# A change to a kernel

A Trainium2 kernel in raw Bass. Each change is traced through the code before it is run; then its result is given, and at the end why.

## The inputs

From the reference program:

~~~python
D_MODEL = 1024
BATCH = 1
SEQ = 256
DEPTH = 2
ROPE_THETA = 10000.0
NORM_EPS = 1e-6
QBLK = 128
NEG = -1e30
A_HEADS = 6
A_HEAD_DIM = 64
A_CONFIGS = ((128, 1), (512, 4), (2048, 16))
B_HEADS = 6
B_NOPE = 64
B_ROPE = 32
B_V = 64
B_Q_LORA = 384
B_KV_LORA = 128
C_HEADS = 4
C_QK = 32
C_V = 2 * C_QK
C_SUBLN_EPS = 1e-5
A_WIDTH = A_HEADS * A_HEAD_DIM
B_WIDTH = B_HEADS * B_V
C_WIDTH = C_HEADS * C_V
MIX_WIDTH = A_WIDTH + B_WIDTH + C_WIDTH
IN_SPLITS = (A_WIDTH, A_WIDTH, A_WIDTH,
             B_Q_LORA, B_KV_LORA, B_ROPE,
             C_HEADS * 2 * C_QK, C_HEADS * 2 * C_QK, C_WIDTH)
IN_COLS = int(sum(IN_SPLITS))
D_FF = 4 * D_MODEL
DEPTH_2 = 4
N_MIXERS = 3
N_RET = len(range(0, DEPTH_2, N_MIXERS))
N_CF = len(range(1, DEPTH_2, N_MIXERS))
N_SC = len(range(2, DEPTH_2, N_MIXERS))
RET_HEADS = 4
RET_DK = D_MODEL // RET_HEADS
RET_VDIM = 2 * D_MODEL
RET_DV = RET_VDIM // RET_HEADS
RET_CHUNK = 128
RET_IN = 2 * D_MODEL + 2 * RET_VDIM
ROPE_BASE = 10000.0
def setup_inputs(seed=0):
    out = dict(first_inputs(seed))
    for name, value in second_inputs(seed + 1).items():
        if name != "x":
            out[name + "_2"] = value
    return out
def setup_inputs(seed=0):
    import zlib
    import numpy as np
    out = dict(_drawn_inputs(seed))
    spreads = {}
    factors = {'mla_q_norm_g': 7.759,
     'mla_kv_norm_g': 3.167,
     'cf_b_pw1_2': 6.71,
     'cf_b_dw_2': 3.241,
     'cf_ln_b_2': 7.594,
     'cf_b_pw2_2': 4.181}
    for name, (base, spread) in spreads.items():
        noise = np.random.default_rng([zlib.crc32(name.encode()), seed]).standard_normal(out[name].shape)
        drawn = base * np.exp(spread * noise) if base else spread * noise
        out[name] = jnp.asarray(drawn.astype(out[name].dtype))
    for name, factor in factors.items():
        out[name] = (out[name] * factor).astype(out[name].dtype)
    return out
~~~

## The kernel

This version passes the check below. Parts that the changes do not touch are left out, as marked.

~~~python
from contextlib import ExitStack
import math
import concourse.bass as bass
from concourse import mybir
F32 = mybir.dt.float32
F32R = mybir.dt.float32r
I32 = mybir.dt.int32
ALU = mybir.AluOpType
ACT = mybir.ActivationFunctionType
AX = mybir.AxisListType
P = 128
D = 1024
S = 256
NT = S // P
# ... lines 15 to 31 left out
RH, RDK, RDV = 4, 256, 512
# ... lines 33 to 35 left out
RING = 4
Z_LEN, TAP_SETS = 284, 8
Z_ACT = ((0, 0), (1, 0), (2, 1), (3, 1), (0, 2), (1, 3))
AHEAD = 3
# ... lines 40 to 64 left out
MLP = "mlp1 mlpf mlp2"
POST = "mlp2 ret cf sc"
class Section:
    def __init__(self, index):
        self.kind, self.layer = SECTIONS[index]
# ... lines 70 to 72 left out
    def slot(self, c):
        return (self.tile0 + c) % RING
    def fill(self, c, i=0):
        return i + (self.tile0 + c) // RING
class Stage:
    def __init__(self, sem, incs):
        self.sem = sem
        self.base = [sum(incs.get(k, 0) for k, _ in SECTIONS[:i]) for i in range(len(SECTIONS) + 1)]
    def at(self, sec, n):
        v = n + self.base[sec.index]
        return max(v, 0) if isinstance(v, int) else v
class Chain:
    def __init__(self, eng, sem):
        self.eng, self.sem, self.n = eng, sem, 0
# ... lines 87 to 93 left out
def build(nc, a, out):
    ctx = ExitStack()
    with ctx:
# ... lines 97 to 106 left out
        u_h = sb("u_h", [P, 2, 2, S], F32R)
        u_l = sb("u_l", [P, 2, 2, S], F32R)
        arena = sb("arena", [P, 16384])
        ident = sb("ident", [P, P])
# ... lines 111 to 121 left out
        ps = ctx.enter_context(nc.psum_tensor("ps", [P, 8, 512], F32))
# ... lines 123 to 156 left out
        ry = region(8192, NT, 2048)
# ... lines 158 to 192 left out
        used = [sem(f"used{i}") for i in range(RING)]
# ... lines 194 to 207 left out
        evac_a = Stage(sem("evac_a"), {"attn": 5, "ret": 12})
        evac_v = Stage(sem("evac_v"), {"attn": 5, "ret": 8})
        feed_T = Stage(sem("feed_T"), {"attn": 4, "ret": 8, "cf": 4})
        feed_hi = Stage(sem("feed_hi"), {**times(16, MLP), "attn": 4, "ret": 8, "cf": 4, "sc": 4})
        feed_lo = Stage(sem("feed_lo"), {**times(16, MLP), "attn": 4, "ret": 8, "cf": 4, "sc": 4})
# ... lines 213 to 246 left out
        ret_scores = Stage(sem("ret_scores"), {"ret": RH})
        ret_decayed = Stage(sem("ret_decayed"), {"ret": RH})
        ret_pv = Stage(sem("ret_pv"), {"ret": RH})
        gn_var = Stage(sem("gn_var"), {"ret": RH, "cf": 2})
        gn_rs = Stage(sem("gn_rs"), {"ret": RH, "cf": 2})
        gn_shift = Stage(sem("gn_shift"), {"ret": RH, "cf": 2})
        y_normed = Stage(sem("y_normed"), {"ret": RH, "cf": 2})
        y_gated = Stage(sem("y_gated"), {"ret": RH})
# ... lines 255 to 265 left out
        gates_sb = Stage(sem("gates_sb"), {"sc": 8})
        z_done = Stage(sem("z_done"), {"sc": 4})
        y_ready = Stage(sem("y_ready"), {"sc": 4})
# ... lines 269 to 278 left out
        def gain(name, index, c):
            r = ROWS[name] + index
            return gcol[:, c, r:r + 1]
# ... lines 282 to 314 left out
        gn = a["ret_gn_g_2"].rearrange("l (h n) -> (l h) n", n=D)
# ... lines 316 to 373 left out
        def _(sp):
            def load(sec, c, view):
                slot = sec.slot(c)
                sp.wait_ge(lo_ready[slot], sec.fill(c))
# ... lines 378 to 391 left out
        def _(pe):
            def tile_ready(sec, c):
                slot = sec.slot(c)
                pe.wait_ge(lo_ready[slot], sec.fill(c) + 1)
                return slot
# ... lines 397 to 420 left out
            def first_group(prev, sec):
                for t in range(NT):
                    for h in range(2):
# ... lines 424 to 429 left out
                        if t == 1:
                            ins.then_inc(used[sec.slot(h)], 1)
                    if t == 0 and slow_feed(prev, sec):
                        feed_x(prev, sec, 1)
            def first_ups(prev, sec):
                for t in range(NT):
                    for j in range(2):
# ... lines 437 to 442 left out
                        if t == 1:
                            ins.then_inc(used[sec.slot(j)], 1)
# ... lines 445 to 456 left out
            def wide(sec, c, n, h, bank0):
                slot = tile_ready(sec, c)
                for kl in range(4):
                    kc = 4 * h + kl
                    for t in range(NT):
                        wsl = slice(kl * n, kl * n + n)
                        ins = three(ps[:, bank0 + t, 0:n], xT_h[:, kc, t * P:(t + 1) * P], xT_l[:, kc, t * P:(t + 1) * P],
                                    w_hi[:, slot, wsl], w_lo[:, slot, wsl], kc == 0, kc == KC - 1)
                ins.then_inc(used[slot], 1)
            def up(sec, bank, c, between=None):
# ... lines 467 to 474 left out
                ins.then_inc(used[slot], 1)
            def up_halves(sec, k, c, between=None):
                slot = tile_ready(sec, c)
                for f in range(2):
                    if f == 1 and between:
                        between()
                    bank = up_bank(k) + f
# ... lines 482 to 489 left out
                ins.then_inc(used[slot], 1)
            def down_part(slot, us, cc, t, h, start, stop):
                wsl = slice(cc * D + h * 512, cc * D + h * 512 + 512)
                return three(ps[:, 2 * t + h, :], u_h[:, us, cc, t * P:(t + 1) * P], u_l[:, us, cc, t * P:(t + 1) * P],
                             w_hi[:, slot, wsl], w_lo[:, slot, wsl], start, stop)
            def down(sec, k, c, first=False):
                pe.wait_ge(feed_lo.sem, feed_lo.at(sec, k + 1))
                slot = tile_ready(sec, c)
                for cc in range(2):
                    for t in range(NT):
                        for h in range(2):
                            ins = down_part(slot, k % 2, cc, t, h, first and cc == 0, False)
                ins.then_inc(used[slot], 1)
            def last_downs(sec, k, c, then):
                for t in range(NT):
                    for h in range(2):
                        for i in range(2):
                            if t == 0 and h == 0:
                                pe.wait_ge(feed_lo.sem, feed_lo.at(sec, k + i + 1))
                                tile_ready(sec, c + i)
                            slot = sec.slot(c + i)
                            down_part(slot, (k + i) % 2, 0, t, h, False, False)
                            ins = down_part(slot, (k + i) % 2, 1, t, h, False, i == 1)
                            if t == 1 and h == 1:
                                ins.then_inc(used[slot], 1)
                                if i == 0:
                                    then(False)
                        if not (t == 1 and h == 1):
                            ins.then_inc(acc_ready.sem, 1)
                then(True)
            def turn_step(sec, k, src, at):
# ... lines 521 to 524 left out
                ins.then_inc(feed_T.sem, 1)
            def out_steps(sec, n, tile0, src, ready, then, order=None):
                for k in range(n):
                    ready(k)
                    if k >= 2:
                        pe.wait_ge(feed_lo.sem, feed_lo.at(sec, k - 1))
                    turn_step(sec, k, src, order[k] if order else k)
                    if 1 <= k < n - 1:
                        down(sec, k - 1, tile0 + k - 1, first=k == 1)
                last_downs(sec, n - 2, tile0 + n - 2, then)
            def mlp(prev, sec, then):
# ... lines 536 to 539 left out
                for k in range(3, STEPS):
                    if k == 3:
                        pe.wait_ge(feed_lo.sem, feed_lo.at(sec, 2))
# ... lines 543 to 547 left out
            def attn(prev, sec, then):
# ... lines 549 to 555 left out
                def latents():
                    pe.wait_ge(evac_a.sem, evac_a.at(sec, 2))
                    pe.wait_ge(evac_v.sem, evac_v.at(sec, 2))
# ... lines 559 to 565 left out
                for p in range(1, 4):
                    if p >= 2:
                        pe.wait_ge(evac_a.sem, evac_a.at(sec, p - 1))
                        pe.wait_ge(evac_v.sem, evac_v.at(sec, p - 1))
# ... lines 570 to 586 left out
                ins.then_inc(used[slot], 1)
                pe.wait_ge(evac_a.sem, evac_a.at(sec, 3))
                pe.wait_ge(evac_v.sem, evac_v.at(sec, 3))
# ... lines 590 to 599 left out
                ins.then_inc(used[slot], 1)
# ... lines 601 to 603 left out
                for s in range(MAPS + 3):
                    if s == 2:
                        pe.wait_ge(evac_a.sem, evac_a.at(sec, 5))
                        pe.wait_ge(evac_v.sem, evac_v.at(sec, 5))
# ... lines 608 to 611 left out
                    if s < MAPS:
# ... lines 613 to 615 left out
                        for j, v in enumerate((q, k)):
                            for t in range(NT):
                                ins = pe.transpose(ps[0:d, 4 + m % 2, j * S + t * P:j * S + (t + 1) * P], v[:, t, :], ident[:])
# ... lines 619 to 628 left out
                    if 0 <= m < MAPS:
                        pe.wait_ge(probs_ready.sem, probs_ready.at(sec, m + 1))
                        pe.wait_ge(pT_sb.sem, pT_sb.at(sec, m - 1))
                        for j in range(3):
                            ins = pe.transpose(ps[:, m % 2, j * P:(j + 1) * P], sm[:, m % 2, j * P:(j + 1) * P], ident[:])
# ... lines 634 to 643 left out
                def ready(k):
                    if k == 1:
                        pe.wait_ge(sub_done.sem, sub_done.at(sec, 1))
                        pe.wait_ge(head_done.sem, head_done.at(sec, MAPS))
                out_steps(sec, 4, 12, mixed, ready, then, OUT_ORDER)
            def ret(prev, sec, then):
                def group(g):
                    if g >= 2:
                        pe.wait_ge(evac_a.sem, evac_a.at(sec, g - 1))
                        pe.wait_ge(evac_v.sem, evac_v.at(sec, min(g - 1, 8)))
                    for h in range(2):
                        wide(sec, 2 * g + h, 512, h, 2 * (g % 2))
                def pv(h):
                    if h >= 2:
                        pe.wait_ge(y_normed.sem, y_normed.at(sec, h - 1))
                    b = 4 + 2 * (h % 2)
                    pe.matmul(ps[:, b, :], rST[:, h, 0:P], rv[:, 0, h * RDV:(h + 1) * RDV], start=True, stop=True)
                    pe.matmul(ps[:, b + 1, :], rST[:, h, P:S], rv[:, 0, h * RDV:(h + 1) * RDV], start=True, stop=False)
                    pe.matmul(ps[:, b + 1, :], rST[:, h, S:S + P], rv[:, 1, h * RDV:(h + 1) * RDV], start=False,
                              stop=True).then_inc(ret_pv.sem, 1)
                first_group(prev, sec)
# ... lines 665 to 671 stand in the diff
                        for t in range(NT):
                            c = 2 * b + j
# ... lines 674 to 680 stand in the diff
                    for kt in range(2):
                        for c in range(2):
                            cq, ck = 2 * h + c, 8 + 2 * h + c
                            dst = ps[:, 4 + h, 0:S] if kt == 0 else ps[:, 4 + h, S:S + P]
                            ins = pe.matmul(dst, rqkT[:, ck, kt * P:(kt + 1) * P], rqkT[:, cq, kt * P:S], start=c == 0, stop=c == 1)
                    ins.then_inc(ret_scores.sem, 1)
                group(9)
                pe.wait_ge(evac_v.sem, evac_v.at(sec, 8))
                pe.wait_ge(ret_decayed.sem, ret_decayed.at(sec, RH))
                pv(0)
                pv(1)
# ... lines 692 to 705 stand in the diff
                def conv(c):
                    if c == 0:
                        pe.wait_ge(taps_ready, 1)
                    if c >= 4:
# ... lines 710 to 717 left out
                def back(c, t):
                    return pe.transpose(ps[:, 4 + 2 * t + c // 4, (c % 4) * P:(c % 4 + 1) * P], ccv[:, c, t * P:(t + 1) * P], ident[:])
# ... lines 720 to 746 left out
                pe.wait_ge(y_normed.sem, y_normed.at(sec, 2))
                out_steps(sec, 4, 8, ch, lambda k: None, then)
            def sc(prev, sec, then):
# ... lines 750 to 773 left out
            for prev, sec in pairs:
                def then(done):
# ... lines 776 to 781 left out
        def _(act):
            def prepare(sec, c):
                if sec.tile0 + c + AHEAD >= N_TILES:
                    return
                slot, fill = sec.slot(c + AHEAD), sec.fill(c + AHEAD)
                act.wait_ge(raw_in[slot], fill * 16 + 16)
                act.wait_ge(used[slot], fill)
                act.activation(w_hi[:, slot, :], w_raw[:, slot, :], ACT.Copy).then_inc(hi_ready[slot], 1)
            def load_row(sec):
                i = sec.layer
# ... lines 792 to 794 left out
            def sum_added(prev, t):
                if prev.kind in POST.split():
                    for h in range(2):
# ... lines 798 to 805 left out
                        else:
                            act.wait_ge(used[prev.slot(prev.tiles - 1)], prev.fill(prev.tiles - 1) + 1)
                            src = ps[:, b, :]
                        scale = r2[:, t:t + 1] if prev.kind == "mlp2" else 1.0
                        act.activation(two(junk)[:, h, :], src, ACT.Square, scale=scale, accum_out=pss[:, b:b + 1]).then_inc(post_sq.sem, 1)
# ... lines 811 to 813 left out
            def sum_x(prev, sec, t):
                if prev is not None:
                    act.wait_ge(x_half.sem, x_half.at(prev, 2 * t + 2))
                act.wait_ge(ss_ready.sem, ss_ready.at(sec, t))
                act.activation(junk, x[:, t, :], ACT.Square, accum_out=ss[:, t:t + 1]).then_inc(ss_ready.sem, 1)
            def feed_x(sec, t):
                for c in range(KC):
                    if c % 2 == 0:
                        act.wait_ge(xT_ready.sem, xT_ready.at(sec, 4 * t + c // 2 + 1))
                    act.activation(xT_h[:, c, t * P:(t + 1) * P], xT_bank(c, t), ACT.Copy,
                                   scale=norm_gain(sec, c)).then_inc(xT_hi.sem, 1)
            def begin(prev, sec):
                for t in range(NT):
                    if t == 1 and sec is not None and sec.kind in ("cf", "sc"):
# ... lines 828 to 831 left out
                        continue
                    if sec.kind in ("cf", "sc"):
                        sum_x(prev, sec, t)
                    feed_x(sec, t)
                if sec is None:
# ... lines 837 to 848 stand in the diff
                    if prev is not None:
                        act.wait_ge(x_half.sem, x_half.at(prev, 4))
                    load_row(sec)
            def mlp(prev, sec):
                begin(prev, sec)
                for t in range(NT):
                    if t == 0:
                        act.wait_ge(wu_ready.sem, wu_ready.at(sec, 1))
# ... lines 857 to 867 stand in the diff
                    act.activation(two(ulow[:, k % 2, :]), ps[:, up_bank(k):up_bank(k) + 2, S:2 * S], ACT.Copy).then_inc(low_sb.sem, 1)
                    prepare(sec, 2 * k - 1)
                    act.wait_ge(used[sec.slot(2 * k - 1)], sec.fill(2 * k - 1) + 1)
                    act.wait_ge(sq_done.sem, sq_done.at(sec, k + 1))
                    act.activation(u_h[:, k % 2, :, :].rearrange("p a b -> p (a b)"), sq[:, k % 2, :], ACT.Copy).then_inc(feed_hi.sem, 1)
                    prepare(sec, 2 * k)
            def evac(sec, g, n=512):
                tile = LAST_B if sec.kind == "attn" and g == 4 else 2 * g + 1
                act.wait_ge(used[sec.slot(tile)], sec.fill(tile) + 1)
                b = 2 * (g % 2)
                if sec.kind == "attn":
                    c = 512 * GROUPS[g]
                    ins = act.activation(pr[:, 0, c:c + n], ps[:, b, 0:n], ACT.Copy, scale=rstd[:, 0:1])
                elif g < 8:
                    dst = rqk[:, 0, 512 * g:512 * g + 512] if g < 4 else rv[:, 0, 512 * (g - 4):512 * (g - 3)]
                    ins = act.activation(dst, ps[:, b, :], ACT.Copy, scale=rstd[:, 0:1])
                else:
                    for t in range(NT):
                        ins = act.activation(rg[:, t, 512 * (g - 8):512 * (g - 7)], ps[:, b + t, :], ACT.Silu, scale=rstd[:, t:t + 1])
                ins.then_inc(evac_a.sem, 1)
            def angles():
                act.wait_ge(angle_ready, 1)
                act.activation(cs[:, :, 1, :], s_r, ACT.Sin)
                act.activation(s_n, s_r, ACT.Sin, scale=0.5).then_inc(sin_ready, 1)
                act.wait_ge(lam_sum, 1)
                act.activation(lexp, lam4, ACT.Exp).then_inc(lam_exp, 1)
            def attn(prev, sec):
                begin(prev, sec)
                act.wait_ge(rstd_ready.sem, rstd_ready.at(sec, 2))
                for p in range(4):
                    if p > 0:
                        evac(sec, p - 1)
                        prepare(sec, 2 * p)
                    if p == 2:
                        act.wait_ge(gains_ready, 1)
                        for c in range(4):
                            act.wait_ge(lat_T.sem, lat_T.at(sec, c // 2 + 1))
                            act.activation(u_h[:, c // 2, c % 2, :], ps[:, 4 + c // 2, (c % 2) * S:(c % 2 + 1) * S], ACT.Copy,
                                           scale=gain("qn" if c < 3 else "kvn", sec.layer, c % 3)).then_inc(lat_hi.sem, 1)
                        act.wait_ge(evac_v.sem, evac_v.at(sec, 2))
# ... lines 908 to 915 left out
                evac(sec, 3)
                prepare(sec, 8)
                act.wait_ge(used[sec.slot(UQ)], sec.fill(UQ) + 1)
                act.wait_ge(lat_rs.sem, lat_rs.at(sec, 1))
                for t in range(NT):
                    for h in range(2):
                        n = BH * BQD // 2
                        ins = act.activation(qb[:, t, :, :].rearrange("p h d -> p (h d)")[:, h * n:(h + 1) * n],
                                             ps[:, 4 + 2 * t + h, 0:n], ACT.Copy, scale=lrs[:, t:t + 1])
# ... lines 925 to 928 left out
                evac(sec, 4, IN_COLS - 2048)
                prepare(sec, 12)
                for s in range(MAPS + 1):
                    if s < MAPS:
# ... lines 933 to 936 left out
                        act.activation(qkT[0:d, m % 2, :], ps[0:d, 4 + m % 2, :], ACT.Copy).then_inc(qkT_sb.sem, 1)
                    m = s - 1
                    if 0 <= m < MAPS:
                        act.wait_ge(max_ready.sem, max_ready.at(sec, m + 1))
                        for t in range(NT):
                            c = slice(0, P) if t == 0 else slice(P, P + S)
                            j = 2 * (m % 2) + t
                            ins = act.activation(sm[:, m % 2, c], sm[:, m % 2, c], ACT.Exp, bias=negmax[:, j:j + 1], scale=-1.0,
                                                 accum_out=zsum[:, j:j + 1])
                        ins.then_inc(probs_ready.sem, 1)
                for k in range(4):
                    act.wait_ge(feed_T.sem, feed_T.at(sec, k + 1))
                    if k >= 2:
                        act.wait_ge(used[sec.slot(12 + k - 2)], sec.fill(12 + k - 2) + 1)
                    act.activation(u_h[:, k % 2, :, :].rearrange("p a b -> p (a b)"), ps[:, 4 + k % 2, :], ACT.Copy).then_inc(feed_hi.sem, 1)
                    if k >= 2:
                        prepare(sec, 11 + k)
            def ret(prev, sec):
                def norm(h):
                    act.wait_ge(gn_shift.sem, gn_shift.at(sec, h + 1))
                    for t in range(NT):
                        j = 2 * h + t
                        ins = act.activation(ry[:, t, h * RDV:(h + 1) * RDV], ps[:, 4 + 2 * (h % 2) + t, :], ACT.Identity,
                                             scale=grs[:, j:j + 1], bias=gshift[:, j:j + 1])
                    ins.then_inc(y_normed.sem, 1)
                begin(prev, sec)
                act.wait_ge(rstd_ready.sem, rstd_ready.at(sec, 2))
                prepare(sec, 1)
                for g in range(1, 8):
                    evac(sec, g - 1)
# ... lines 967 to 974 stand in the diff
                act.wait_ge(qk_T.sem, qk_T.at(sec, 8))
                act.dma_start(rD.rearrange("p h n -> p (h n)"), a["c_decay"]).then_inc(decay_in.sem, 16)
                prepare(sec, 17)
                prepare(sec, 18)
                evac(sec, 8, 512)
                prepare(sec, 19)
                prepare(sec, 20)
                evac(sec, 9, 512)
# ... lines 983 to 1006 stand in the diff
                    act.activation(ccv[:, c, :], ps[:, c % 4, 0:S], ACT.Identity, bias=gain("bdw", 0, c)).then_inc(conv_a.sem, 1)
                begin(prev, sec)
                for t in range(NT):
                    if t == 0:
                        act.wait_ge(wu_ready.sem, wu_ready.at(sec, 1))
                    else:
                        act.wait_ge(used[sec.slot(1)], sec.fill(1) + 1)
                    act.activation(cwide[:, t, :], ps[:, t, :], ACT.Copy).then_inc(wu_sb.sem, 1)
                for j in range(4):
# ... lines 1016 to 1020 left out
                    else:
                        act.wait_ge(used[sec.slot(2 * j + 1)], sec.fill(2 * j + 1) + 1)
                    act.wait_ge(glu_done.sem, glu_done.at(sec, j - 1))
                    for f in range(2):
                        c = 2 * j + f
                        ins = act.activation(csg[:, j % 2, f, :], ps[:, 4 + (2 * j + 1) % 4, f * S:(f + 1) * S], ACT.Sigmoid,
                                             bias=gain("bpw1", 1, c))
# ... lines 1028 to 1034 left out
                    for t, g in Z_ACT:
                        ins = act.activation(z_pair(j)[32 * t:32 * t + 32, g, :, :], cz[32 * g:32 * g + 32, 2 * j:2 * j + 2, t:t + Z_LEN], ACT.Copy)
# ... lines 1037 to 1041 left out
                for t in range(NT):
                    act.wait_ge(gn_shift.sem, gn_shift.at(sec, t + 1))
                    act.activation(two(ch[:, t, :]), ps[:, 4 + 2 * t:6 + 2 * t, :], ACT.Identity, scale=grs[:, t:t + 1],
                                   bias=gshift[:, t:t + 1]).then_inc(y_normed.sem, 1)
                for k in range(4):
                    act.wait_ge(feed_T.sem, feed_T.at(sec, k + 1))
                    act.wait_ge(feed_lo.sem, feed_lo.at(sec, k - 1))
                    for f in range(2):
                        c = 2 * k + f
                        ins = act.activation(csl[:, k % 2, f, :], ps[:, 4 + k % 2, f * S:(f + 1) * S], ACT.Silu,
                                             scale=gain("lng", 0, c), bias=gain("lnb", 0, c))
                    ins.then_inc(silu_done.sem, 1)
                    act.wait_ge(silu_done.sem, silu_done.at(sec, k + 1))
                    if k >= 2:
                        act.wait_ge(used[sec.slot(8 + k - 2)], sec.fill(8 + k - 2) + 1)
                    act.activation(u_h[:, k % 2, :, :], csl[:, k % 2, :, :], ACT.Copy).then_inc(feed_hi.sem, 1)
                    if k >= 2:
                        prepare(sec, 7 + k)
            def sc(prev, sec):
                def high(k):
                    act.wait_ge(y_ready.sem, y_ready.at(sec, k + 1))
                    if k >= 2:
                        act.wait_ge(used[sec.slot(SC_OUT[k - 2])], sec.fill(SC_OUT[k - 2]) + 1)
                    act.activation(u_h[:, k % 2, :, :], sy[:, k % 2, :, :], ACT.Copy).then_inc(feed_hi.sem, 1)
                begin(prev, sec)
                for t in range(NT):
                    if t == 0:
                        act.wait_ge(wu_ready.sem, wu_ready.at(sec, 1))
                    else:
                        act.wait_ge(used[sec.slot(1)], sec.fill(1) + 1)
                    act.activation(swide[:, t, :], ps[:, t, :], ACT.Copy).then_inc(wu_sb.sem, 1)
                for n in range(15):
# ... lines 1074 to 1079 left out
                    if q < 2:
                        if n < 2:
                            act.wait_ge(uT_ready.sem, uT_ready.at(sec, n + 1))
                        else:
                            act.wait_ge(used[sec.slot(n)], sec.fill(n) + 1)
# ... lines 1085 to 1087 left out
                        act.activation(dst[:, j % 2, :, :].rearrange("p a b -> p (a b)"), ps[:, 4 + (3 * j + q) % 4, :],
                                       ACT.Copy).then_inc(gates_sb.sem, 1)
# ... lines 1090 to 1103 left out
            act.dma_start(ident[:], a["c_ident"]).then_inc(ident_in, 16)
# ... lines 1105 to 1120 left out
        def _(pool):
# ... lines 1122 to 1140 left out
            def mlp(sec):
# ... lines 1142 to 1152 left out
                for i in range(8):
                    g, n = i // 2, slice(i % 2 * half, (i % 2 + 1) * half)
                    pool.wait_ge(feed_lo.sem, feed_lo.at(sec, i + 4))
# ... lines 1156 to 1158 left out
            def attn(sec):
# ... lines 1160 to 1173 left out
                pool.wait_ge(evac_a.sem, evac_a.at(sec, 5))
                pool.wait_ge(evac_v.sem, evac_v.at(sec, 5))
# ... lines 1176 to 1184 left out
            def ret(sec):
# ... lines 1186 to 1199 left out
        def _(vec):
            step = Chain(vec, vec_step)
            tt, ts, stt = vec.tensor_tensor, vec.tensor_scalar, vec.scalar_tensor_tensor
            def prepare(sec, c):
                if sec.tile0 + c + AHEAD < N_TILES:
                    slot = sec.slot(c + AHEAD)
                    vec.wait_ge(hi_ready[slot], sec.fill(c + AHEAD) + 1)
                    tt(w_lo[:, slot, :], w_raw[:, slot, :], w_hi[:, slot, :].bitcast(F32), ALU.subtract).then_inc(lo_ready[slot], 1)
# ... lines 1208 to 1211 left out
            def add(prev, t):
# ... lines 1213 to 1217 left out
                for h in range(2):
# ... lines 1219 to 1223 left out
                    else:
                        vec.wait_ge(used[prev.slot(prev.tiles - 1)], prev.fill(prev.tiles - 1) + 1)
                    if prev.kind == "attn":
                        tt(x[:, t, c], ps[:, b, :], x[:, t, c], ALU.add).then_inc(x_half.sem, 1)
                    elif prev.kind == "mlp1":
                        stt(x[:, t, c], ps[:, b, :], r2[:, t:t + 1], x[:, t, c], ALU.mult, ALU.add).then_inc(x_half.sem, 1)
                    elif prev.kind == "mlpf":
                        stt(x[:, t, c], ps[:, b, :], r2[:, t:t + 1], x[:, t, c], ALU.mult, ALU.add).then_inc(xf_half.sem, 1)
                    elif prev.kind == "cf":
                        tt(chh[:, t, c], ps[:, b, :], cbias[:, c], ALU.add).then_inc(hh_ready.sem, 1)
                    elif prev.kind == "mlp2":
                        ins = stt(part[:, c], ps[:, b, :], r2[:, t:t + 1], row[:, c], ALU.mult, ALU.mult)
# ... lines 1236 to 1240 left out
                if prev.kind in POST.split():
# ... lines 1242 to 1245 left out
                    for h in range(2):
                        c = slice(h * 512, (h + 1) * 512)
                        stt(x[:, t, c], part[:, c], prs[:, t:t + 1], x[:, t, c], ALU.mult, ALU.add).then_inc(x_half.sem, 1)
                if prev.kind == "mlpf":
                    vec.wait_ge(xf_half.sem, xf_half.at(prev, 2 * t + 2))
                    vec.wait_ge(fin_rs.sem, fin_rs.at(prev, t + 1))
                    for h in range(2):
                        c = slice(h * 512, (h + 1) * 512)
                        stt(x[:, t, c], x[:, t, c], frs[:, t:t + 1], row[:, c], ALU.mult, ALU.mult).then_inc(x_half.sem, 1)
            def feed_x(sec, t):
                for c in range(KC):
                    if c % 2 == 0:
                        vec.wait_ge(xT_hi.sem, xT_hi.at(sec, 8 * t + c + 2))
                    stt(xT_l[:, c, t * P:(t + 1) * P], xT_bank(c, t), norm_gain(sec, c),
                        xT_h[:, c, t * P:(t + 1) * P].bitcast(F32), ALU.mult, ALU.subtract).then_inc(xT_lo.sem, 1)
            def begin(prev, sec):
                for t in range(NT):
# ... lines 1263 to 1266 left out
                    if sec.kind in ("cf", "sc"):
# ... lines 1268 to 1273 left out
            def mlp(prev, sec):
                def low(k):
                    vec.wait_ge(feed_hi.sem, feed_hi.at(sec, k + 1))
                    src = ps[:, 4 + k, :] if k < 2 else sq[:, k % 2, :]
                    tt(u_l[:, k % 2, :, :].rearrange("p a b -> p (a b)"), src,
                       u_h[:, k % 2, :, :].rearrange("p a b -> p (a b)").bitcast(F32), ALU.subtract).then_inc(feed_lo.sem, 1)
                begin(prev, sec)
                for t in range(NT):
                    vec.wait_ge(relu_done.sem, relu_done.at(sec, t + 1))
# ... lines 1283 to 1294 stand in the diff
                    for t in range(4):
                        for g in range(4):
                            ins = vec.tensor_copy(tap_col[32 * t:32 * t + 32, g, :],
                                                  tap_rows[32 * g:32 * g + 32, t, :, :].rearrange("p c r -> p (c r)"))
                    ins.then_inc(taps_in, 1)
                for k in range(2, STEPS):
# ... lines 1301 to 1303 left out
                    vec.wait_ge(feed_lo.sem, feed_lo.at(sec, k - 1))
                    stt(sq[:, k % 2, :], uadd[:, k % 2, :], 0.0, uadd[:, k % 2, :], ALU.max, ALU.mult).then_inc(sq_done.sem, 1)
                    prepare(sec, 2 * k - 1)
                    low(k)
# ... lines 1308 to 1316 left out
            def angles():
# ... lines 1318 to 1325 left out
                step.link(ts(s_n, s_n, magic, None, ALU.subtract))
                src = s_ang
                for part in TWO_PI_PARTS:
                    step.link(stt(s_r, s_n, -part, src, ALU.mult, ALU.add))
# ... lines 1330 to 1338 left out
            def finish_setup():
                vec.wait_ge(sin_ready, 1)
                step.link(stt(cs[:, :, 0, :], s_n, -2.0, s_n, ALU.mult, ALU.mult))
# ... lines 1342 to 1344 left out
                step.link(tt(neglam, le[:, :, 1], le[:, :, 0], ALU.subtract))
                for l in range(DEPTH1):
                    lam_init = 0.8 - 0.6 * math.exp(-0.3 * l)
                    ts(neglam[:, l:l + 1], neglam[:, l:l + 1], lam_init, None, ALU.subtract)
                    ins = ts(sub_g[:, l, :], sub_g[:, l, :], 1.0 - lam_init, None, ALU.mult)
                step.link(ins)
            def attn(prev, sec):
                c64, s64 = [rope[:, t, 0:32] for t in range(NT)], [rope[:, t, 32:64] for t in range(NT)]
                c32, s32 = [rope[:, t, 64:80] for t in range(NT)], [rope[:, t, 80:96] for t in range(NT)]
                def evac(p, n=512):
                    tile = LAST_B if p == 4 else 2 * p + 1
                    vec.wait_ge(used[sec.slot(tile)], sec.fill(tile) + 1)
                    c = 512 * GROUPS[p]
                    ts(pr[:, 1, c:c + n], ps[:, 2 * (p % 2) + 1, 0:n], rstd[:, 1:2], None, ALU.mult).then_inc(evac_v.sem, 1)
# ... lines 1359 to 1377 left out
                for c in range(4):
                    vec.wait_ge(lat_hi.sem, lat_hi.at(sec, c // 2 * 2 + 2))
                    stt(u_l[:, c // 2, c % 2, :], ps[:, 4 + c // 2, (c % 2) * S:(c % 2 + 1) * S],
                        gain("qn" if c < 3 else "kvn", sec.layer, c % 3), u_h[:, c // 2, c % 2, :].bitcast(F32),
                        ALU.mult, ALU.subtract).then_inc(lat_lo.sem, 1)
                prepare(sec, 5)
                vec.wait_ge(evac_a.sem, evac_a.at(sec, 2))
                vec.wait_ge(evac_v.sem, evac_v.at(sec, 2))
# ... lines 1386 to 1396 left out
                vec.wait_ge(evac_a.sem, evac_a.at(sec, 4))
                vec.wait_ge(evac_v.sem, evac_v.at(sec, 4))
# ... lines 1399 to 1407 left out
                vec.wait_ge(used[sec.slot(UKV)], sec.fill(UKV) + 1)
# ... lines 1409 to 1419 left out
                for s in range(1, MAPS + 3):
                    m = s - 1
                    if m < MAPS:
                        scale = head(m)[4]
# ... lines 1424 to 1433 left out
                    if m >= 0:
# ... lines 1435 to 1442 left out
                        else:
                            t2 = tmp[:, 0:128].rearrange("p (t d) -> p t d", t=NT)
                            step.link(tt(t2, src, rzb, ALU.mult))
                            stt(dst, t2, neglam[:, sec.layer:sec.layer + 1], dst, ALU.mult, ALU.add).then_inc(head_done.sem, 1)
# ... lines 1447 to 1460 left out
                    if s == C_END + 4:
                        vec.wait_ge(sub_rs.sem, sub_rs.at(sec, 1))
                        for t in range(NT):
                            v = mc[:, t, :].rearrange("p (h d) -> p h d", d=CV)
                            step.link(tt(v, v, srs[:, 4 * t:4 * t + 4].unsqueeze(2).to_broadcast([P, CH, CV]), ALU.mult))
                            ins = tt(v, v, sub_g[:, sec.layer, :].unsqueeze(1).to_broadcast([P, CH, CV]), ALU.mult)
                        ins.then_inc(sub_done.sem, 1)
                for k in range(4):
                    vec.wait_ge(feed_hi.sem, feed_hi.at(sec, k + 1))
                    tt(u_l[:, k % 2, :, :].rearrange("p a b -> p (a b)"), ps[:, 4 + k % 2, :],
                       u_h[:, k % 2, :, :].rearrange("p a b -> p (a b)").bitcast(F32), ALU.subtract).then_inc(feed_lo.sem, 1)
                    if k >= 2:
                        prepare(sec, 11 + k)
            def ret(prev, sec):
                def evac(g):
                    vec.wait_ge(used[sec.slot(2 * g + 1)], sec.fill(2 * g + 1) + 1)
                    dst = rqk[:, 1, 512 * g:512 * g + 512] if g < 4 else rv[:, 1, 512 * (g - 4):512 * (g - 3)]
                    ts(dst, ps[:, 2 * (g % 2) + 1, :], rstd[:, 1:2], None, ALU.mult).then_inc(evac_v.sem, 1)
# ... lines 1479 to 1486 left out
                def shift(h):
                    vec.wait_ge(gn_rs.sem, gn_rs.at(sec, h + 1))
                    j = 2 * h
                    stt(gshift[:, j:j + 2], mv[:, j:j + 2, 0], -1.0, grs[:, j:j + 2], ALU.mult, ALU.mult).then_inc(gn_shift.sem, 1)
                def gate(h):
                    vec.wait_ge(y_normed.sem, y_normed.at(sec, h + 1))
                    vec.wait_ge(evac_a.sem, evac_a.at(sec, 8 + h + 1))
                    v = ry[:, :, h * RDV:(h + 1) * RDV]
                    tt(v, v, rg[:, :, h * RDV:(h + 1) * RDV], ALU.mult).then_inc(y_gated.sem, 1)
# ... lines 1496 to 1499 left out
                for g in range(8):
                    evac(g)
                    if g < 7:
                        prepare(sec, 2 * g + 2)
                    if g in (3, 4, 5, 6):
                        t, j = divmod(g - 3, 2)
                        vec.wait_ge(evac_a.sem, evac_a.at(sec, 4))
                        if g == 3:
                            vec.wait_ge(evac_v.sem, evac_v.at(sec, 4))
                        i = (g - 3) % 2
                        ins = rotate(vec, step, rqk[:, t, j * D:(j + 1) * D].rearrange("p (h d) -> p h d", d=RDK), RH, RDK // 2,
                                     cs[:, t, 0, :], cs[:, t, 1, :], rope_ra[i].rearrange("p a b -> p (a b)"),
                                     rope_rb[i].rearrange("p a b -> p (a b)"))
                        ins.then_inc(rope_done.sem, 1)
# ... lines 1514 to 1521 stand in the diff
                prepare(sec, 18)
                vec.wait_ge(decay_in.sem, decay_in.at(sec, 16))
                for h in range(RH):
                    vec.wait_ge(ret_scores.sem, ret_scores.at(sec, h + 1))
# ... lines 1526 to 1529 left out
                statistics(1)
                shift(0)
                shift(1)
                gate(0)
# ... lines 1534 to 1557 stand in the diff
                vec.memset(cz[:, :, CFK - 1 + S:], 0.0)
                begin(prev, sec)
                prepare(sec, 0)
                def glu(j):
                    vec.wait_ge(sig_ready.sem, sig_ready.at(sec, j + 1))
                    if j == 0:
                        vec.wait_ge(uT_ready.sem, uT_ready.at(sec, 2))
                    else:
                        vec.wait_ge(used[sec.slot(2 * j)], sec.fill(2 * j) + 1)
                    for f in range(2):
                        c = 2 * j + f
                        ins = stt(cz[:, c, CFK - 1:CFK - 1 + S], ps[:, 4 + 2 * j % 4, f * S:(f + 1) * S], gain("bpw1", 0, c),
# ... lines 1570 to 1595 left out
                for t in range(NT):
                    vec.wait_ge(gn_rs.sem, gn_rs.at(sec, t + 1))
                    stt(gshift[:, t:t + 1], mv[:, t:t + 1, 0], -1.0, grs[:, t:t + 1], ALU.mult, ALU.mult).then_inc(gn_shift.sem, 1)
                for k in range(4):
                    vec.wait_ge(feed_hi.sem, feed_hi.at(sec, k + 1))
                    tt(u_l[:, k % 2, :, :], csl[:, k % 2, :, :], u_h[:, k % 2, :, :].bitcast(F32), ALU.subtract).then_inc(feed_lo.sem, 1)
# ... lines 1602 to 1604 left out
            def sc(prev, sec):
                def low(k):
                    vec.wait_ge(feed_hi.sem, feed_hi.at(sec, k + 1))
                    tt(u_l[:, k % 2, :, :], sy[:, k % 2, :, :], u_h[:, k % 2, :, :].bitcast(F32), ALU.subtract).then_inc(feed_lo.sem, 1)
                vec.wait_ge(feed_lo.sem, feed_lo.at(prev, STEPS))
# ... lines 1610 to 1613 left out
                for j in range(4):
# ... lines 1615 to 1618 left out
                    vec.wait_ge(used[sec.slot(h)], sec.fill(h) + 1)
# ... lines 1620 to 1633 left out
                    vec.wait_ge(feed_lo.sem, feed_lo.at(sec, j - 1))
# ... lines 1635 to 1688 left out
~~~

## The check

Each version is built for the chip and then run in the instruction-level simulator with its race detector on. The run must end, and the outputs must be finite and agree with the reference within bounds. A version can fail by a data race, a semaphore race, a deadlock, NaN or inf, wrong values, a read of memory that it has not written, or a refusal by the build. The simulator fills memory that was never written with NaN and refuses most reads of bytes that still belong to an earlier tile. The race detector takes semaphore waits and drains, with what follows from them, as order. Queue order serves between TensorE's matmuls and transposes, except in the row-tile case below; on another engine it does not order a compute instruction's write after an earlier compute instruction's read, whatever the distance. It also counts as data races, when nothing orders them, two engines on one PSUM bank and 32-partition quadrant, reads included; two matmuls from different row tiles of one tiling mode into one bank and quadrant; and two Pool instructions in which different Q7 cores both read or both write the same 16 partitions, the cores being counted from each operand's start partition. A wait on an engine's compute instruction covers its earlier compute instructions. Most reads of SBUF or PSUM bytes last written under another tensor's name are refused, padding included.

## Change 1, to the kernel above

~~~diff
--- before.py
+++ after.py
@@ -665,7 +665,7 @@
                 for g in range(1, 8):
                     group(g)
                 pe.wait_ge(rope_done.sem, rope_done.at(sec, 4))
-                for b in range(8):
+                def turn_qk(b):
                     if b >= 4:
                         pe.wait_ge((qk_a if b % 2 == 0 else qk_v).sem, (qk_a if b % 2 == 0 else qk_v).at(sec, b // 2 - 1))
                     for j in range(2):
@@ -674,7 +674,14 @@
                             ins = pe.transpose(ps[:, 4 + b % 4, j * S + t * P:j * S + (t + 1) * P],
                                                rqk[:, t, c * P:(c + 1) * P], ident[:])
                     ins.then_inc(qk_T.sem, 1)
-                group(8)
+                for b in range(4):
+                    turn_qk(b)
+                pe.wait_ge(evac_a.sem, evac_a.at(sec, 7))
+                pe.wait_ge(evac_v.sem, evac_v.at(sec, 7))
+                wide(sec, 16, 512, 0, 0)
+                for b in range(4, 8):
+                    turn_qk(b)
+                wide(sec, 17, 512, 1, 0)
                 pe.wait_ge(qk_a.sem, qk_a.at(sec, 4))
                 pe.wait_ge(qk_v.sem, qk_v.at(sec, 4))
                 for h in range(RH):
@@ -692,14 +699,34 @@
                 group(10)
                 pv(2)
                 pv(3)
+                def turn_y(k, bank):
+                    pe.wait_ge(y_gated.sem, y_gated.at(sec, k // 2 + 1))
+                    for c in range(2):
+                        for t in range(NT):
+                            ins = pe.transpose(ps[:, bank, c * S + t * P:c * S + (t + 1) * P],
+                                               ry[:, t, (2 * k + c) * P:(2 * k + c + 1) * P], ident[:])
+                    ins.then_inc(feed_T.sem, 1)
+                pe.wait_ge(evac_a.sem, evac_a.at(sec, 11))
+                turn_y(0, 0)
+                turn_y(1, 1)
                 group(11)
-                def ready(k):
-                    if k == 0:
-                        pe.wait_ge(y_normed.sem, y_normed.at(sec, RH))
-                    if k == 1:
+                pe.wait_ge(y_normed.sem, y_normed.at(sec, RH))
+                turn_y(2, 4)
+                pe.wait_ge(feed_lo.sem, feed_lo.at(sec, 2))
+                slot = tile_ready(sec, 24)
+                for t in range(NT):
+                    if t == 1:
                         pe.wait_ge(evac_a.sem, evac_a.at(sec, 12))
-                    pe.wait_ge(y_gated.sem, y_gated.at(sec, k // 2 + 1))
-                out_steps(sec, 8, 24, ry, ready, then)
+                    for cc in range(2):
+                        for h in range(2):
+                            ins = down_part(slot, 0, cc, t, h, cc == 0, False)
+                ins.then_inc(used[slot], 1)
+                for k in range(3, 8):
+                    if k > 3:
+                        pe.wait_ge(feed_lo.sem, feed_lo.at(sec, k - 1))
+                    turn_y(k, 4 + k % 2)
+                    down(sec, k - 2, 22 + k)
+                last_downs(sec, 6, 30, then)
             def cf(prev, sec, then):
                 first_ups(prev, sec)
                 turn_ups(sec, 0, cwide, lambda: pe.wait_ge(wu_sb.sem, wu_sb.at(sec, 1)))
@@ -837,12 +864,13 @@
                     return
                 if prev is not None:
                     prepare(sec, -1)
-                    prepare(sec, 0)
+                    if sec.kind not in MLP.split():
+                        prepare(sec, 0)
                 else:
                     for c in range(-AHEAD, 1):
                         prepare(sec, c)
                     load_constants()
-                if sec.kind not in ("cf", "sc"):
+                if sec.kind in ("attn", "ret"):
                     for t in range(NT):
                         sum_x(prev, sec, t)
                 if sec.kind not in ("attn", "mlp1"):
@@ -857,11 +885,13 @@
                     else:
                         act.wait_ge(used[sec.slot(1)], sec.fill(1) + 1)
                     act.activation(relu[:, t, :], ps[:, t, :], ACT.Relu).then_inc(relu_done.sem, 1)
-                prepare(sec, 1)
-                prepare(sec, 2)
+                    prepare(sec, t)
                 for k in range(2):
                     act.wait_ge(uT_ready.sem, uT_ready.at(sec, k + 1))
                     act.activation(u_h[:, k, :, :].rearrange("p a b -> p (a b)"), ps[:, 4 + k, :], ACT.Copy).then_inc(feed_hi.sem, 1)
+                for t in range(NT):
+                    sum_x(prev, sec, t)
+                prepare(sec, 2)
                 for k in range(2, STEPS):
                     act.wait_ge(used[sec.slot(2 * k - 2)], sec.fill(2 * k - 2) + 1)
                     act.wait_ge(sum_done.sem, sum_done.at(sec, k - 3))
@@ -967,8 +997,9 @@
                     prepare(sec, 2 * g)
                     prepare(sec, 2 * g + 1)
                 evac(sec, 7)
-                prepare(sec, 16)
                 for b in range(0, 8, 2):
+                    if b == 4:
+                        prepare(sec, 16)
                     act.wait_ge(qk_T.sem, qk_T.at(sec, b + 1))
                     act.activation(rqkT[:, 2 * b:2 * b + 2, :].rearrange("p a b -> p (a b)"), ps[:, 4 + b % 4, :],
                                    ACT.Copy).then_inc(qk_a.sem, 1)
@@ -983,24 +1014,27 @@
                 norm(0)
                 norm(1)
                 prepare(sec, 21)
+                evac(sec, 10, 512)
                 prepare(sec, 22)
-                evac(sec, 10, 512)
+                def high(k):
+                    act.wait_ge(feed_T.sem, feed_T.at(sec, k + 1))
+                    if k >= 2:
+                        act.wait_ge(used[sec.slot(24 + k - 2)], sec.fill(24 + k - 2) + 1)
+                    for c in range(2):
+                        g = 2 * (sec.layer // 3) + (2 * k + c) // 8
+                        ins = act.activation(u_h[:, k % 2, c, :], ps[:, k if k < 2 else 4 + k % 2, c * S:(c + 1) * S], ACT.Copy,
+                                             scale=gain("gn", g, (2 * k + c) % 8))
+                    ins.then_inc(feed_hi.sem, 1)
+                high(0)
+                high(1)
                 norm(2)
                 norm(3)
                 prepare(sec, 23)
                 prepare(sec, 24)
                 evac(sec, 11, 512)
-                for k in range(8):
-                    act.wait_ge(feed_T.sem, feed_T.at(sec, k + 1))
-                    if k >= 2:
-                        act.wait_ge(used[sec.slot(24 + k - 2)], sec.fill(24 + k - 2) + 1)
-                    for c in range(2):
-                        g = 2 * (sec.layer // 3) + (2 * k + c) // 8
-                        ins = act.activation(u_h[:, k % 2, c, :], ps[:, 4 + k % 2, c * S:(c + 1) * S], ACT.Copy,
-                                             scale=gain("gn", g, (2 * k + c) % 8))
-                    ins.then_inc(feed_hi.sem, 1)
-                    if k >= 2:
-                        prepare(sec, 23 + k)
+                for k in range(2, 8):
+                    high(k)
+                    prepare(sec, 23 + k)
             def cf(prev, sec):
                 def conv_out(c):
                     act.wait_ge(conv_e.sem, conv_e.at(sec, c + 1))
@@ -1283,12 +1317,12 @@
                     stt(usq[:, t, :], ps[:, t, :], 0.0, relu[:, t, :], ALU.max, ALU.mult).then_inc(sq_done.sem, 1)
                     if t == 0:
                         prepare(sec, 0)
+                prepare(sec, 1)
+                low(0)
+                low(1)
                 vec.wait_ge(ss_ready.sem, ss_ready.at(sec, 2))
                 step.link(ts(ms, ss, 1.0 / D, EPS, ALU.mult, ALU.add))
                 vec.reciprocal(r2, ms).then_inc(r2_ready.sem, 1)
-                prepare(sec, 1)
-                low(0)
-                low(1)
                 prepare(sec, 2)
                 if before_cf(sec):
                     vec.wait_ge(taps_sorted, 1)
@@ -1514,8 +1548,9 @@
                         vec.wait_ge(rope_done.sem, rope_done.at(sec, g - 2))
                     if g < 7:
                         prepare(sec, 2 * g + 3)
-                prepare(sec, 16)
                 for b in range(1, 8, 2):
+                    if b == 5:
+                        prepare(sec, 16)
                     vec.wait_ge(qk_T.sem, qk_T.at(sec, b + 1))
                     vec.tensor_copy(rqkT[:, 2 * b:2 * b + 2, :].rearrange("p a b -> p (a b)"), ps[:, 4 + b % 4, :]).then_inc(qk_v.sem, 1)
                 prepare(sec, 17)
@@ -1534,24 +1569,26 @@
                 gate(1)
                 prepare(sec, 21)
                 prepare(sec, 22)
+                def low(k):
+                    vec.wait_ge(feed_hi.sem, feed_hi.at(sec, k + 1))
+                    for c in range(2):
+                        g = 2 * (sec.layer // 3) + (2 * k + c) // 8
+                        ins = stt(u_l[:, k % 2, c, :], ps[:, k if k < 2 else 4 + k % 2, c * S:(c + 1) * S], gain("gn", g, (2 * k + c) % 8),
+                                  u_h[:, k % 2, c, :].bitcast(F32), ALU.mult, ALU.subtract)
+                    ins.then_inc(feed_lo.sem, 1)
                 statistics(2)
                 statistics(3)
+                low(0)
+                low(1)
                 shift(2)
                 shift(3)
                 gate(2)
                 prepare(sec, 23)
                 prepare(sec, 24)
-                for k in range(8):
-                    if k == 2:
-                        gate(3)
-                    vec.wait_ge(feed_hi.sem, feed_hi.at(sec, k + 1))
-                    for c in range(2):
-                        g = 2 * (sec.layer // 3) + (2 * k + c) // 8
-                        ins = stt(u_l[:, k % 2, c, :], ps[:, 4 + k % 2, c * S:(c + 1) * S], gain("gn", g, (2 * k + c) % 8),
-                                  u_h[:, k % 2, c, :].bitcast(F32), ALU.mult, ALU.subtract)
-                    ins.then_inc(feed_lo.sem, 1)
-                    if k >= 2:
-                        prepare(sec, 23 + k)
+                gate(3)
+                for k in range(2, 8):
+                    low(k)
+                    prepare(sec, 23 + k)
             def cf(prev, sec):
                 vec.wait_ge(feed_lo.sem, feed_lo.at(prev, STEPS))
                 vec.memset(cz[:, :, 0:CFK - 1], 0.0)
~~~

### Trace

1. Inventory in diff order.
   - PE ret: `turn_qk(b)` is split 0–3 / 4–7 around `wide(sec, 16, ..., 0, 0)`, and `wide(sec, 17, ..., 1, 0)` follows (banks 0–1 and 4–7).
   - PE ret tail: `turn_y(0, 0)` and `turn_y(1, 1)` come before `group(11)`; `out_steps` is replaced by an inline first down on tile 24, turns 2–7, downs on tiles 25–29, and `last_downs(sec, 6, 30, then)`.
   - ACT begin: `prepare(sec, 0)` is dropped for MLP kinds, and the `sum_x` loop after it is kept only for attn and ret.
   - ACT mlp: `prepare(sec, t)` goes inside the relu loop, both `sum_x` calls follow the feeds, then `prepare(sec, 2)`.
   - ACT ret: `prepare(sec, 16)` moves to b == 4; `evac(10)` goes before `prepare(22)`; `high(0)` and `high(1)` go before `norm(2)`.
   - Vector mlp: `prepare(1)`, `low(0)`, `low(1)` go before the `ss_ready` wait.
   - Vector ret: `prepare(16)` goes to b == 5; `low(0)` and `low(1)` follow `statistics(3)`; `gate(3)` precedes the k loop.

2. Does tile 16 overwrite an unread group? `group(8)` would wait evac_a 7 and evac_v min(7, 8) = 7. The new lines wait exactly those. Group 6 was the last user of banks 0 and 1, and its evacuations are the seventh. Tile 16 needs `prepare(13)`: ACT runs it at g = 6, Vector at g = 5 (2g + 3 = 13). No wait on something later in the queues.

3. Do the transposes between tiles 16 and 17 disturb the open sum? `turn_qk` writes `4 + b % 4`, banks 4–7. The Trainium skill's PSUM page gives the zero region as one bank × the quadrants written, so the bits of banks 0 and 1 survive. `kc` runs 0–3 with start at 0, then 4–7 with stop at 7.

4. Can the moved `prepare(16)` block? It makes tile 19 and needs tile 15 used, which group 7 gives. ACT copies b = 0 and 2 first, Vector b = 1 and 3. PE's turn 4 waits qk_a 1, turn 5 qk_v 1, turn 6 qk_a 2, turn 7 qk_v 2: all four are supplied before either engine reaches `prepare(16)`. Vector then waits hi_ready for tile 19, issued by ACT before its qk_T 5 wait. `prepare(17)` needs tile 16 used, which now comes earlier; `prepare(18)` needs tile 17, issued after turn 7 without waiting for it. Scores still wait qk_a 4 and qk_v 4, so banks 4–7 are drained.

5. Early turns in banks 0 and 1. Group 10 used them; `pe.wait_ge(evac_a.sem, evac_a.at(sec, 11))` counts evac(10). `turn_y(0, 0)` reads ry columns 0–255 and `turn_y(1, 1)` 256–511, both head 0; y_gated 1 is `gate(0)`, which waited y_normed 1. Highest PSUM column is 1·256 + 128 + 128 = 512, exactly one bank. `norm(2)` and `norm(3)` write ry columns from 1024 up, disjoint.

6. Is there a cycle in this stretch? ACT: norm(0), norm(1), prepare(21), evac(10), prepare(22), high(0), high(1), norm(2). PE: group 10, pv(2) on y_normed 1, pv(3) on y_normed 2, evac_a 11, turns 0 and 1. `prepare(21)` needs tile 20 used and `prepare(22)` tile 21, both from group 10. Vector: gate(0), gate(1) on evac_a 10, prepare(21), prepare(22), statistics(2) and (3) after pv(2) and pv(3), low(0), low(1), shift(2). `high(0)` waits feed_T 1, fed by gate(0), which Vector has passed. `low(0)` waits feed_hi 1, which needs no shift(2). `norm(2)` waits gn_shift 3, reached after low(1). The chain runs forward only.

7. Two engines on one bank? ACT reads bank 0 in high(0) while PE may write bank 1. Vector reads bank 0 only at feed_hi 1, after ACT finished it; bank 1 likewise at feed_hi 2. `group(11)` writes banks 2 and 3 after evac_a 10. norm(2) reads 4 and 5 while Vector's low(1) has bank 1. Distinct banks throughout.

8. The first down. It waits feed_lo 2, so both readers of banks 0 and 1 are finished. With t = 0 it writes banks 0 and 1; at t = 1 it waits evac_a 12, so group 11's banks 2 and 3 are read. Each bank gets start at cc = 0 only. Operand slot 0 of `u_h` and `u_l` holds k = 0, tile 24 comes from `prepare(21)`. Is evac(11) reachable? prepare(23) and (24) need tiles 22 and 23 used, from group 11, and norm(3) precedes it. Yes.

9. Turn 2 lost its feed_lo wait. Bank 4 held pv(2); y_normed 4 covers ACT's norms, and Vector's statistics precede its shifts, so turns 2 and 3 into banks 4 and 5 are ordered. k = 4 waits feed_lo 3, the last reader of bank 4, and y_gated 3. k = 3 downs step 1 with tile 25, k = 7 downs step 5 with tile 29. The last pair is steps 6 and 7 with tiles 30 and 31. feed_T, feed_hi and feed_lo each total 8, matching the Stage constants.

10. Reuse of `u_h` and `u_l`: high(2) waits tile 24 used, high(7) tile 29, exactly the earlier down on that parity. low(k) follows feed_hi, so it inherits that. prepare(25) to prepare(30) stay one per k; the next section's −1 is tile 31's turn. Vector's gate(3) waits y_normed 4 and evac_a 12, neither depending on low(2).

11. MLP preparation. ACT now does −1 in begin, 0 after the first relu, 1 after the second. Vector's `prepare(sec, 0)` sits after relu_done 1, so hi_ready for tile 3 follows. Relu 0 needs wu_ready 1, whose group uses tiles 0 and 1, prepared by the section before (ret ends with prepare(30)). prepare(1) needs tile 0 used, granted at t = 1. Could PE need tile 5 before the turns? Vector's prepare(2) already followed low(1), so tile 5 was never ready earlier.

12. Moved sums. Does Vector wait ss_ready 2 while ACT waits on Vector? ACT's sums wait x_half of the previous section and their own chain; Vector's two lows precede and need only feed_hi. x is next changed by a later `add` on Vector, after its own ss_ready wait. `junk` is written later now; its placement is left out. By then uT_ready 2 shows the ups transposed, so relu and usq have been consumed; sq waits behind Vector's ss_ready wait. cf and sc keep their sums in begin, and attn and ret keep theirs, so each section counts 2.

13. New operands: Copy with a `[P, 1]` gain from PSUM to SBUF on ACT and `stt` with one PSUM input on Vector are the forms already printed; only the bank index changes. Region definitions (lines 123–192), which would show a `u_h` or `junk` alias, are left out.

14. Weighing: nothing traced fails. The riskiest access is the tile-24 down into banks 0–3, closed by feed_lo 2 for the first pair and evac_a 12 for the second. The residue is unseen aliasing. The forecast is that the version passes.

Verdict before the run: it passes the check (chance of passing: 87 in 100).

### Result

The version passed the check. It also gave the right result on a Trainium2 chip.

## Why change 1 passed

A near version deadlocked:

~~~text
DeadlockException: Deadlock detected!
simulate(): machine quiescent with 17 timeline(s) still parked — deadlock:
  core 0 I-13478: parked on SemWait { wait: SyncWait { sync_type: semaphore, id: 113, ant_name: Some("used1"), wait_mode: sem_ge_imm, wait_value: Some(32), wait_reg: None }, receive_overhead_ns: 8 }
  core 0 I-15082: parked on SemWait { wait: SyncWait { sync_type: semaphore, id: 138, ant_name: Some("post_sum"), wait_mode: sem_ge_imm, wait_value: Some(1), wait_reg: None }, receive_overhead_ns: 35 }
[cut]
~~~

From that version to this one:

~~~diff
--- before.py
+++ after.py
@@ -726,6 +726,5 @@
                         pe.wait_ge(feed_lo.sem, feed_lo.at(sec, k - 1))
                     turn_y(k, 4 + k % 2)
-                    if k < 7:
-                        down(sec, k - 2, 22 + k)
+                    down(sec, k - 2, 22 + k)
                 last_downs(sec, 6, 30, then)
             def cf(prev, sec, then):
~~~

The easiest place to break is the hand-unrolled output tail in `ret`. `high(7)` overwrites parity 1 of `u_h`, so it waits for `used` of tile 24 + 7 − 2 = 29. Only `down(sec, k - 2, 22 + k)` at k = 7 releases that tile. It multiplies step 5, while `last_downs(sec, 6, 30, then)` covers steps 6 and 7 with tiles 30 and 31.

The near version guarded that line with `if k < 7`, so tile 29 was never consumed. The message shows a wait on `used1` for 32. That is likely `high(7)`: with a `tile0` of 96 (inferred; section offsets are not printed), tile 29 has slot 125 % 4 = 1 and needs 125 // 4 + 1 = 32. Without `high(7)` there is no feed_hi 8, hence no `low(7)` and no feed_lo 8. `last_downs` waits for that value at i = 1. The `post_sum` wait is likely downstream.

The deciding rule is in the code: every weight tile needs its one `used` increment before a wait counts it. The early bank use is sound too: feed_lo 2 frees banks 0 and 1, and evac_a 12 frees banks 2 and 3 before the first down writes them.

The trace in hindsight. The forecast was right. Steps 9 and 10 decided it: k = 7 downs step 5 with tile 29, and `high(7)` waits for tile 29, the release the near version lost. Step 7 is false in "norm(2) reads 4 and 5 while Vector's low(1) has bank 1": `norm(2)` waits gn_shift 3, and `shift(2)` follows `low(1)` on Vector, so the two do not overlap, as step 6 had found. Step 12's view of `junk` rested on left-out placement and an inference from uT_ready 2. Step 13 left aliasing of `u_h` open; the passing run settles both doubts for these lines.

To carry over. When a helper loop that feeds, consumes and releases ring tiles is unrolled by hand, list each step with its tile from first to last. Check that every `used` wait in the feeding engine on which the final waits depend has its releasing matmul issued before them.
